# A change to a kernel

A Trainium2 kernel in Tile for eight cores. Each change is traced through the code before it is run; then its result is given, and at the end why.

## The inputs

From the reference program:

~~~python
D_MODEL = 1024
BATCH = 1
SEQ = 512
DEPTH = 1
D_MIX = D_MODEL
POOL_WIDTH = D_MIX // 4
POOL_WINDOWS = (2, 4, 8, 16)
POOL_GROUP = POOL_WIDTH // len(POOL_WINDOWS)
ATT_WIDTH = D_MIX - POOL_WIDTH
HEAD_DIM = 64
N_ATT_HEADS = ATT_WIDTH // HEAD_DIM
DILATED_GROUPS = ((128, 1), (512, 4), (2048, 16))
ATT_BLOCK = 128
N_BUCKETS = 32
MAX_DISTANCE = 2048
N_EXPERTS = 32
TOP_K = 4
D_FF = D_MODEL
SWIGLU_LIMIT = 7.0
SWIGLU_ALPHA = 1.702
MOE_BLOCK = 128
RMS_EPS = 1e-5
NEG_INF = -1e30
kernel_name = 'hybrid_pool_dilated_attn_moe'
_drawn_inputs = setup_float32
def setup_float32(seed: int = 0) -> dict:
    key = jax.random.key(0)
    ks = jax.random.split(key, 16)
    f32 = jnp.float32
    n_in = POOL_WIDTH + 3 * ATT_WIDTH
    nrm = lambda k, shape, scale: jax.random.normal(k, shape, f32) * scale
    return {
        'x': jax.random.normal(ks[0], (BATCH, SEQ, D_MODEL), f32),
        'norm1_g': 1.0 + nrm(ks[1], (DEPTH, D_MODEL), 0.05),
        'w_in': nrm(ks[2], (DEPTH, D_MODEL, n_in), D_MODEL ** -0.5),
        'pool_w': nrm(ks[3], (DEPTH, len(POOL_WINDOWS), POOL_GROUP, POOL_GROUP), POOL_GROUP ** -0.5),
        'pool_scale': 1.0 + nrm(ks[4], (DEPTH, POOL_WIDTH), 0.1),
        'rel_bias': nrm(ks[5], (N_BUCKETS, N_ATT_HEADS), 0.5),
        'w_out': nrm(ks[6], (DEPTH, D_MIX, D_MODEL), D_MIX ** -0.5),
        'norm2_g': 1.0 + nrm(ks[7], (DEPTH, D_MODEL), 0.05),
        'router_w': nrm(ks[8], (DEPTH, D_MODEL, N_EXPERTS), D_MODEL ** -0.5),
        'router_b': nrm(ks[9], (DEPTH, N_EXPERTS), 0.01),
        'w_gate_up': nrm(ks[10], (DEPTH, N_EXPERTS, D_MODEL, 2 * D_FF), D_MODEL ** -0.5),
        'b_gate_up': nrm(ks[11], (DEPTH, N_EXPERTS, 2 * D_FF), 0.02),
        'w_down': nrm(ks[12], (DEPTH, N_EXPERTS, D_FF, D_MODEL), D_FF ** -0.5),
        'b_down': nrm(ks[13], (DEPTH, N_EXPERTS, D_MODEL), 0.02),
        'final_g': 1.0 + nrm(ks[14], (D_MODEL,), 0.05),
    }
def setup_float32(seed=0):
    import zlib
    import numpy as np
    out = dict(_drawn_inputs(seed))
    spreads = {}
    factors = {'b_gate_up': 5.538, 'b_down': 6.299}
    for name, (base, spread) in spreads.items():
        noise = np.random.default_rng([zlib.crc32(name.encode()), seed]).standard_normal(out[name].shape)
        drawn = base * np.exp(spread * noise) if base else spread * noise
        out[name] = __import__('jax').numpy.asarray(drawn.astype(out[name].dtype))
    for name, factor in factors.items():
        out[name] = (out[name] * factor).astype(out[name].dtype)
    return out
def setup_inputs():
    return {k: jnp.asarray(v).astype(jnp.bfloat16) for k, v in setup_float32(0).items()}
~~~

## The kernel

This version passes the check below.

~~~python
import math
from contextlib import ExitStack
import ml_dtypes
import numpy as np
import concourse.bass as bass
import concourse.tile as tile
from concourse import mybir
from concourse.kernels.custom_comms.operand import get_peer_info
from concourse.libnrt import ArmIdentity
BF = mybir.dt.bfloat16
F32 = mybir.dt.float32
HF = mybir.dt.float16
ALU = mybir.AluOpType
ACT = mybir.ActivationFunctionType
AX = mybir.AxisListType
G8 = [list(range(8))]
CORES = ("core_a", "core_b", "hbm")
CAP = 64
EPS = 1e-5
NEG = -30000.0
WBUFS = 13
DEPTH = 4
N0, N1 = 18, 22
BUCKET_STARTS = [*range(16), 16, 22, 30, 40, 54, 73, 99, 134, 182, 246, 332, 450]
def input_shard_spec():
    return {
        "w_gate_up": (None, CORES, None, None),
        "b_gate_up": (None, CORES, None),
        "w_down": (None, CORES, None, None),
    }
def _bf(a):
    return np.asarray(a, np.float32).astype(ml_dtypes.bfloat16)
def _bias_rows():
    m = np.zeros((34, 640), np.float32)
    for j in range(639):
        delta = 511 - j
        if delta < 0:
            m[32, j] = NEG
            continue
        bucket = max(b for b, s in enumerate(BUCKET_STARTS) if s <= delta)
        m[bucket, j] = 1.0
        mult = (delta <= 128) + (delta % 4 == 0) + (delta % 16 == 0)
        if mult == 0:
            m[32, j] = NEG
        else:
            hi = float(_bf(math.log(mult)))
            m[32, j] = hi
            m[33, j] = math.log(mult) - hi
    return _bf(m)
def _pool_bands():
    out = np.zeros((8, 128, 3, 128), np.float32)
    for c in range(8):
        w = (2, 4, 8, 16)[c // 2]
        for s in range(128):
            for t in range(128):
                if 0 <= t - s < w:
                    out[c, s, 0, t] = 1.0 / min(t + 1, w)
                    out[c, s, 1, t] = 1.0 / w
                if t == s:
                    out[c, s, 0, t] -= 1.0
                    out[c, s, 1, t] -= 1.0
                if t + 128 - s < w:
                    out[c, s, 2, t] = 1.0 / w
    return _bf(out)
def _const_bf():
    eye = np.eye(128, dtype=np.float32)
    tri = np.zeros((128, 128), np.float32)
    one = np.zeros((128, 128), np.float32)
    for k in range(64):
        one[k, :] = 1.0
        for m in range(128):
            tri[k, m] = 1.0 if k < m % 64 else 0.0
    iota = np.broadcast_to(np.arange(1, CAP + 1, dtype=np.float32)[None], (128, CAP))
    return _bf(np.concatenate([eye, eye[::-1], tri, one, iota], axis=1))
def kernel(tc, ins, outs):
    with ExitStack() as es:
        _Kernel(tc, ins, outs, es).run()
class _Kernel:
    def __init__(self, tc, ins, outs, es):
        self.tc, self.nc, self.ins, self.out = tc, tc.nc, ins, outs[0]
        self.pool = es.enter_context(tc.sbuf_pool(name="main", bufs=1))
        self.wp = es.enter_context(tc.sbuf_pool(name="wts", bufs=1))
        self.psp = es.enter_context(tc.psum_pool(name="ps", bufs=1))
        self.drp = es.enter_context(tc.tile_pool(name="dr", bufs=1, space=bass.MemoryType.DRAM))
    def T(self, shape, dt, name, **kw):
        return self.pool.tile(shape, dt, name=name, **kw)
    def PS(self, dt=F32, last=False):
        return self.psp.tile([128, 512 if dt == F32 else 1024], dt, tag="pl" if last else "ps", bufs=1 if last else 7, name="ps")
    def run(self):
        with self.tc.manual_schedule(engines={mybir.EngineType.PE, mybir.EngineType.SP, mybir.EngineType.Pool}):
            self.body()
    def exchange(self, dst, src, **pattern):
        tc = self.tc
        with tc.collective(replica_groups=G8, shared_outs=[dst], sems=1) as cc:
            (s0,) = cc.sems
            inc = cc.remote_dma_broadcast_einops(dst, src, remote_sem=s0, **pattern)
            cc.wait_inc(s0, inc, acquire=[dst])
    def stream(self):
        ins = self.ins
        for i in range(16):
            e, j = divmod(i, 4)
            t = self.gu[e, j] = self.wp.tile([128, 8, 2, 256], BF, tag="w", bufs=WBUFS, name="gu")
            src = ins["w_gate_up"][0, e].rearrange("(k p) c -> p k c", p=128)
            for g in range(2):
                for kh in range(2):
                    yield self.wdma(t[:, 4 * kh:4 * kh + 4, g, :], src[:, 4 * kh:4 * kh + 4, g * 1024 + 256 * j:g * 1024 + 256 * j + 256])
        for i in range(8):
            q, e2 = divmod(i, 2)
            t = self.wp.tile([128, 2, 8, 256], BF, tag="w", bufs=WBUFS, name="wd")
            for ee in range(2):
                e = 2 * e2 + ee
                self.wd[q, e] = t[:, ee]
                src = ins["w_down"][0, e].rearrange("(f p) c -> p f c", p=128)
                for fh in range(2):
                    yield self.wdma(t[:, ee, 4 * fh:4 * fh + 4, :], src[:, 4 * fh:4 * fh + 4, q * 256:(q + 1) * 256])
    def weights(self, upto, after=None):
        while len(self.wq) < upto and next(self.wgen, None) is not None:
            if after is not None:
                self.dep(self.wq[-1], after.ins, "turn")
                after = None
    def dep(self, later, earlier, reason):
        self.tc.add_manual_dep(later, earlier.name, mybir.DependencyInfo(mybir.DependencyClass.Sync, mybir.DependencyReason.DATA), reason=reason)
    def wdma(self, dst, src):
        d = self.nc.sync.dma_start(out=dst, in_=src)
        if len(self.wq) >= DEPTH:
            self.dep(d.ins, self.wq[-DEPTH], "pace")
        self.wq.append(d.ins)
        return d
    def body(self):
        tc, nc, ins, out = self.tc, self.nc, self.ins, self.out
        T, PS = self.T, self.PS
        PE, DVE, SC, POOL, SP = nc.tensor, nc.vector, nc.scalar, nc.gpsimd, nc.sync
        self.gu, self.wd, self.wq, self.wgen = {}, {}, [], self.stream()
        SLOW = dict(allow_slow_non_contiguous=True)
        cbf_d = nc.inline_tensor(_const_bf(), name="cbf")
        oh_d = nc.inline_tensor(_bias_rows(), name="onehot")
        band_d = nc.inline_tensor(_pool_bands(), name="bands")
        def ids(eng):
            pid = eng.partition_id()
            grp = eng.snap(pid // 2)
            odd = eng.snap(pid % 2)
            return pid, grp, odd, eng.snap(grp * 3 + odd * 2), eng.snap(grp * 3 + 1)
        wz = T([128, 512], BF, "wz")
        DVE.memset(wz[:], 0.0)
        mhalf = T([128, 1], F32, "mhalf")
        POOL.memset(mhalf[:], -0.5)
        onesf = T([128, 128], F32, "onesf")
        POOL.memset(onesf[:], 1.0)
        lw = T([34, 2], BF, "lw")
        DVE.memset(lw[:], 1.0)
        cbf = T([128, 128 * 4 + CAP], BF, "cbf_s")
        SC.dma_start(out=cbf[:], in_=cbf_d[:, :])
        rowsb = T([8, 128], BF, "rowsb")
        SC.dma_start(out=rowsb[0:8, :], in_=ins["norm1_g"][0].rearrange("(k p) -> k p", p=128))
        xall = T([128, 4, 1024], BF, "xall", tag="s2")
        for i in range(4):
            SP.dma_start(out=xall[:, i, :], in_=ins["x"][0, i * 128:(i + 1) * 128, :])
        ident, flip, tri, ones = (cbf[:, 128 * n:128 * n + 128] for n in range(4))
        iota = cbf[:, 512:512 + CAP]
        wraw = T([128, 8, 416], BF, "wraw", tag="s4")
        win = ins["w_in"][0].rearrange("(k p) c -> p k c", p=128)
        pid, grp, odd, hA, hB = ids(SP)
        for o, src, n in ((0, hA * 64 + 256, 64), (64, hB * 64 + 256, 64), (128, hA * 64 + 1024, 64), (192, hB * 64 + 1024, 64),
                          (256, hA * 64 + 1792, 64)):
            SP.dma_start(out=wraw[:, :, o:o + n], in_=win[:, :, bass.ds(src, n)])
        ppid, pgrp, podd, pA, pB = ids(POOL)
        POOL.dma_start(out=lw[0:32, 0:1], in_=ins["rel_bias"][:, bass.ds(pA, 1)], **SLOW)
        POOL.dma_start(out=lw[0:32, 1:2], in_=ins["rel_bias"][:, bass.ds(pB, 1)], **SLOW)
        oh = T([34, 640], BF, "oh")
        POOL.dma_start(out=oh[:], in_=oh_d[:, :])
        identh = T([128, 128], HF, "identh")
        DVE.tensor_copy(identh[:], ident)
        identf = T([128, 128], F32, "identf")
        DVE.tensor_copy(identf[:], ident)
        pfill = PS(last=True)
        def fill(n, cols=512, bank=pfill):
            for _ in range(n):
                PE.matmul(bank[:, :cols], wz[:, 0:128], wz[:, :cols], start=True, stop=True)
        fill(6)
        g1c = T([128, 8], F32, "g1c")
        prow = PS(BF)
        pxT = [PS(BF) for _ in range(4)]
        ss = T([128, 4], F32, "ss")
        ms = T([128, 4], F32, "ms")
        rs = T([128, 4], F32, "rs1")
        diag = T([128, 4, 128], F32, "diag", tag="sgd")
        bline = self.drp.tile([2, 640], HF, name="bline")
        line = T([2, 640], HF, "line")
        for i in range(4):
            for k in range(8):
                PE.transpose(pxT[k // 2][:, (k % 2) * 512 + i * 128:(k % 2) * 512 + i * 128 + 128], xall[:, i, k * 128:(k + 1) * 128], ident)
            if i == 0:
                PE.transpose(prow[:, 0:8], rowsb[0:8, :], ident[0:8, 0:8])
                DVE.tensor_copy(g1c[:], prow[:, 0:8])
            junk = T([128, 1024], BF, "junk", bufs=2)
            if i == 2:
                DVE.scalar_tensor_tensor(junk[:], xall[:, i, :], 1.0, xall[:, i, :], op0=ALU.mult, op1=ALU.mult, accum_out=ss[:, i:i + 1])
            else:
                SC.activation(junk[:], xall[:, i, :], ACT.Square, accum_out=ss[:, i:i + 1])
            POOL.tensor_scalar(ms[:, i:i + 1], ss[:, i:i + 1], 1.0 / 1024.0, EPS, op0=ALU.mult, op1=ALU.add)
            POOL.tensor_tensor(rs[:, i:i + 1], ms[:, i:i + 1], mhalf[:], op=ALU.pow)
            POOL.tensor_scalar(diag[:, i, :], identf[:], rs[:, i:i + 1], None, op0=ALU.mult)
        for c0, n in ((0, 512), (512, 128)):
            ps = PS()
            PE.matmul(ps[0:2, :n], lw[:], oh[:, c0:c0 + n], start=True, stop=True)
            DVE.tensor_copy(line[:, c0:c0 + n], ps[0:2, :n])
        SP.dma_start(out=bline[:], in_=line[:])
        for o, src, n in ((320, hB * 64 + odd * 32 + 1792, 32), (352, grp * 64, 64)):
            SP.dma_start(out=wraw[:, :, o:o + n], in_=win[:, :, bass.ds(src, n)])
        self.weights(2)
        tab = T([128, 2, 512], HF, "tab")
        SP.dma_start(out=tab[:], in_=bass.AP(tensor=bline[:].tensor, offset=0, ap=[[1, 128], [640, 2], [1, 512]]))
        hT = T([128, 8, 512], HF, "hT", tag="s1")
        for k in range(8):
            pv = pxT[k // 2][:, (k % 2) * 512:(k % 2) * 512 + 512]
            if k % 2:
                SC.activation(hT[:, k, :], pv, ACT.Copy, scale=g1c[:, k:k + 1])
            else:
                DVE.tensor_scalar(hT[:, k, :], pv, g1c[:, k:k + 1], None, op0=ALU.mult)
        rows2 = T([72, 128], BF, "rows2")
        band = T([128, 3, 128], BF, "band")
        POOL.dma_start(out=band[:], in_=band_d[bass.ds(ppid, 1)].rearrange("a p b t -> p (a b) t"))
        plw = T([64, 32], BF, "plw")
        POOL.dma_start(out=plw[:], in_=ins["pool_w"][0][bass.ds(pgrp, 1), :, bass.ds(podd * 32, 32)].rearrange("a p d -> p (a d)"), **SLOW)
        pscb = T([128, 1], BF, "pscb")
        DVE.memset(pscb[:], 1.0)
        POOL.dma_start(out=pscb[96:128, :], in_=ins["pool_scale"][0, bass.ds(ppid * 32, 32)].rearrange("(p a) -> p a", a=1), **SLOW)
        psc = T([128, 1], F32, "psc")
        wo = T([128, 8, 1024], BF, "wo", tag="s3")
        wod = ins["w_out"][0]
        wo2 = wod[256:1024, :].rearrange("(p h c) n -> h c p n", p=4, h=3, c=64)
        wos = wo[:].rearrange("q (p o) n -> q p o n", o=2)
        SP.dma_start(out=wos[0:64, :, 0, :], in_=wo2[0])
        SP.dma_start(out=wos[0:64, :, 1, :], in_=wo2[2])
        SP.dma_start(out=wos[64:96, :, 0, :], in_=wo2[1, 0:32])
        SP.dma_start(out=wos[64:96, :, 1, :], in_=wo2[1, 32:64])
        SP.dma_start(out=wo[96:128, :, :], in_=wod[0:256, :].rearrange("(r c) n -> c r n", c=32))
        self.weights(N0)
        xo = T([128, 512], BF, "xo")
        g2b = T([128, 512], BF, "g2b")
        gfb = T([128, 512], BF, "gfb")
        for h in range(2):
            hs = slice(64 * h, 64 * h + 64)
            cs = slice(512 * h, 512 * h + 512)
            POOL.dma_start(out=xo[hs, :], in_=ins["x"][0, bass.ds(ppid * 64, 64), cs])
            POOL.dma_start(out=g2b[hs, :], in_=ins["norm2_g"][0, cs].partition_broadcast(64))
        rw = T([128, 8, 32], BF, "rw")
        POOL.dma_start(out=rows2[64:72, :], in_=ins["norm2_g"][0].rearrange("(k p) -> k p", p=128))
        POOL.dma_start(out=rows2[0:64, :], in_=ins["b_gate_up"][0].rearrange("e (f p) -> (e f) p", p=128))
        POOL.dma_start(out=rw[:], in_=ins["router_w"][0].rearrange("(k p) e -> p k e", p=128))
        rb = T([128, 32], BF, "rb")
        POOL.dma_start(out=rb[:], in_=ins["router_b"][0].partition_broadcast(128))
        bdn = T([32, 1024], BF, "bdn")
        POOL.dma_start(out=bdn[:], in_=ins["b_down"][0])
        for h in range(2):
            POOL.dma_start(out=gfb[64 * h:64 * h + 64, :], in_=ins["final_g"][512 * h:512 * h + 512].partition_broadcast(64))
        POOL.tensor_copy(psc[:], pscb[:])
        rec = T([128, 8, 64], HF, "rec")
        every = T([128, 8, 512], BF, "every", tag="s2")
        gall = T([128, 8, 4], BF, "gall")
        rall = T([128, 8, 1], F32, "rall")
        block = ExitStack()
        cc = block.enter_context(tc.collective(replica_groups=G8, shared_outs=[rec[:], every[:], gall[:], rall[:]], sems=4))
        qs = T([128, 512], BF, "qs")
        ks = T([128, 512], BF, "ks")
        psq, psk, prs = PS(), PS(), PS()
        fill(2)
        for k in range(8):
            PE.matmul(psq[:], wraw[:, k, 0:128], hT[:, k, :], start=k == 0, stop=k == 7)
            if k % 2:
                i = k // 2
                PE.matmul(prs[:, i * 128:(i + 1) * 128], onesf[:], diag[:, i, :], start=True, stop=True)
        rsb = T([128, 512], F32, "rsb", tag="hn", bufs=2)
        SC.copy(rsb[:], prs[:])
        for k in range(8):
            PE.matmul(psk[:], wraw[:, k, 128:256], hT[:, k, :], start=k == 0, stop=k == 7)
        DVE.scalar_tensor_tensor(qs[:], psq[:], 0.125, rsb[:], op0=ALU.mult, op1=ALU.mult)
        DVE.tensor_tensor(ks[:], psk[:], rsb[:], op=ALU.mult)
        mix = PS()
        items = [(i, h) for i in (3, 2, 1, 0) for h in range(2)]
        vu = T([128, 4, 160], HF, "vu")
        st = {}
        def scores(n):
            i, h = items[n]
            w = 128 * (i + 1)
            rows = slice(64 * h, 64 * h + 64)
            ps = PS()
            PE.matmul(ps[:, :w], qs[rows, i * 128:(i + 1) * 128], ks[rows, 0:w], start=True, stop=False)
            PE.matmul(ps[:, :w], flip, tab[:, h, 384 - 128 * i:512], start=False, stop=True)
            nm = T([128, 1], F32, "nm", bufs=4)
            DVE.tensor_reduce(nm[:], ps[:, :w], AX.X, ALU.max, negate=True)
            pr = T([128, 512], HF, "pr", bufs=4)
            ll = T([128, 1], F32, "ll", bufs=4)
            SC.activation(pr[:, :w], ps[:, :w], ACT.Exp, bias=nm[:], accum_out=ll[:])
            rl = T([128, 1], F32, "rl", bufs=4)
            DVE.reciprocal(rl[:], ll[:])
            DVE.tensor_scalar(pr[:, :w], pr[:, :w], rl[:], None, op0=ALU.mult)
            st[n] = pr
        def transposes(n):
            i, h = items[n]
            w = 128 * (i + 1)
            pr = st[n]
            pt = PS(HF)
            for j in range(i + 1):
                PE.transpose(pt[:, j * 128:(j + 1) * 128], pr[:, j * 128:(j + 1) * 128], identh[:])
            pts = T([128, 512], HF, "pts", bufs=3)
            (DVE.tensor_copy if h else SC.copy)(pts[:, :w], pt[:, :w])
            st[n] = pts
        def values(n):
            i, h = items[n]
            dv = slice(0, 64) if h == 0 else slice(64, 96)
            for j in range(i + 1):
                PE.matmul(mix[dv, i * 128:(i + 1) * 128], vu[:, j, dv], st[n][:, j * 128:(j + 1) * 128], start=j == 0, stop=j == i)
        mine = T([128, 8, 64], HF, "mine")
        mixv = mix[:].rearrange("p (s t) -> p s t", s=8)
        def evac(i):
            DVE.tensor_scalar(mine[:, 2 * i:2 * i + 2, :], mixv[:, 2 * i:2 * i + 2, :], psc[:], None, op0=ALU.mult)
        def vproj(ih):
            ps = PS()
            for ii in range(2):
                i = 2 * ih + ii
                for k in range(8):
                    PE.matmul(ps[:, ii * 160:ii * 160 + 160], hT[:, k, i * 128:(i + 1) * 128], wraw[:, k, 256:416], start=k == 0, stop=k == 7)
            DVE.tensor_tensor(vu[:, 2 * ih:2 * ih + 2, :], ps[:, 0:320].rearrange("p (a b) -> p a b", a=2),
                              rs[:, 2 * ih:2 * ih + 2].unsqueeze(2).to_broadcast([128, 2, 160]), op=ALU.mult)
        vproj(0)
        for n in range(2):
            scores(n)
        vproj(1)
        for n in range(2, 4):
            scores(n)
        psb = PS()
        for i in range(4):
            PE.matmul(psb[0:64, i * 128:(i + 1) * 128], vu[:, i, 96:160], band[:, 0 if i == 0 else 1, :], start=True, stop=i == 0)
            if i:
                PE.matmul(psb[0:64, i * 128:(i + 1) * 128], vu[:, i - 1, 96:160], band[:, 2, :], start=False, stop=True)
        pooled = T([64, 512], HF, "pooled")
        SC.copy(pooled[:], psb[0:64, :])
        for n in range(8):
            transposes(n)
            fill(2, 256)
            if n + 4 < 8:
                scores(n + 4)
            if n == 1:
                PE.matmul(mix[96:128, :], plw[:], pooled[:], start=True, stop=True, tile_position=(0, 96))
            if n:
                values(n - 1)
            if n in (2, 4, 6):
                evac(4 - n // 2)
        values(7)
        evac(0)
        fill(4)
        send0 = cc.remote_dma_broadcast_einops(rec[:], mine[:], remote_sem=cc.sems[0], rearrange="R P S F -> S P R F")
        cc.wait_inc(cc.sems[0], send0, acquire=[rec[:]])
        self.weights(N1, cc.last_trigger)
        pair = T([128, 2, 64], F32, "pair")
        POOL.tensor_tensor(pair[:, 0, :], identf[:, 0:64], identf[:, 64:128], op=ALU.add)
        POOL.tensor_scalar(pair[:, 0, :], pair[:, 0, :], 1.0 / 1024.0, None, op0=ALU.mult)
        POOL.tensor_copy(pair[:, 1, :], pair[:, 0, :])
        pairv = pair[:].rearrange("p a b -> p (a b)")
        prow = PS(BF)
        PE.transpose(prow[:, 0:72], rows2[:], ident[0:72, 0:72])
        cols = T([128, 72], F32, "cols")
        SC.copy(cols[:], prow[:, 0:72])
        upb = T([128, 4, 8], F32, "upb")
        POOL.tensor_scalar(upb[:], cols[:, 0:64].rearrange("p (e g f) -> p e g f", g=2, f=8)[:, :, 1, :], 1.0, None, op0=ALU.add)
        rwg = T([128, 8, 32], F32, "rwg")
        POOL.tensor_tensor(rwg[:], rw[:], cols[:, 64:72].unsqueeze(2).to_broadcast([128, 8, 32]), op=ALU.mult)
        px = [PS(), PS()]
        for c in range(2):
            for r in range(8):
                for h in range(2):
                    PE.matmul(px[c][64 * h:64 * h + 64, 0:256], rec[:, r, :], wo[:, r, 512 * h + 256 * c:512 * h + 256 * c + 256], start=r == 0, stop=False)
            PE.matmul(px[c][:, 0:256], ident, xo[:, 256 * c:256 * c + 256], start=False, stop=True)
        x2 = T([128, 512], F32, "x2")
        junk2 = T([128, 512], BF, "junk2")
        def rstd_of(cols_, name):
            pp = PS()
            for n_, c_ in enumerate(cols_):
                PE.matmul(pp[:, 0:1], pairv, c_, start=n_ == 0, stop=n_ == len(cols_) - 1)
            s2 = T([128, 1], F32, name + "m")
            DVE.tensor_scalar(s2[:], pp[:, 0:1], EPS, None, op0=ALU.add)
            r_ = T([128, 1], F32, name + "r")
            POOL.tensor_tensor(r_[:], s2[:], mhalf[:], op=ALU.pow)
            return r_
        s1 = T([128, 2], F32, "n2s")
        SC.activation(junk2[:, 0:256], px[0][:, 0:256], ACT.Square, accum_out=s1[:, 0:1])
        DVE.tensor_copy(x2[:, 0:256], px[0][:, 0:256])
        SC.activation(junk2[:, 256:512], px[1][:, 0:256], ACT.Square, accum_out=s1[:, 1:2])
        DVE.tensor_copy(x2[:, 256:512], px[1][:, 0:256])
        pxt = PS()
        for c in range(2):
            PE.transpose(pxt[:, c * 128:(c + 1) * 128], x2[:, c * 128:(c + 1) * 128], identf[:])
        rstd2 = rstd_of([s1[:, 0:1], s1[:, 1:2]], "n2")
        h2 = T([128, 512], BF, "h2")
        DVE.scalar_tensor_tensor(h2[:], x2[:], rstd2[:], g2b[:], op0=ALU.mult, op1=ALU.mult)
        send1 = cc.remote_dma_broadcast_einops(every[:], h2[:], remote_sem=cc.sems[1], repeat="R p f -> S p R f")
        for c in range(2, 4):
            PE.transpose(pxt[:, c * 128:(c + 1) * 128], x2[:, c * 128:(c + 1) * 128], identf[:])
        x2t = T([128, 512], F32, "x2t", tag="hn", bufs=2)
        SC.copy(x2t[:], pxt[:])
        plg = PS()
        for kk in range(8):
            h, c = kk // 4, kk % 4
            for dup in range(2):
                PE.matmul(plg[64 * dup:64 * dup + 64, 0:32], x2t[:, c * 128 + 64 * h:c * 128 + 64 * h + 64], rwg[:, kk, :], start=kk == 0, stop=kk == 7)
        lg = T([128, 32], F32, "lg")
        DVE.scalar_tensor_tensor(lg[:], plg[:, 0:32], rstd2[:], rb[:], op0=ALU.mult, op1=ALU.add)
        v8 = T([128, 8], F32, "v8")
        DVE.max(v8[:], lg[:])
        nv = T([128, 1], F32, "nv")
        DVE.tensor_scalar(nv[:], v8[:, 0:1], -1.0, None, op0=ALU.mult)
        ex = T([128, 32], F32, "ex")
        SC.activation(ex[:], lg[:], ACT.Exp, bias=nv[:])
        em = T([128, 32], F32, "em")
        es_ = T([128, 1], F32, "es_")
        DVE.scalar_tensor_tensor(em[:], lg[:], v8[:, 3:4], ex[:], op0=ALU.is_ge, op1=ALU.mult, accum_out=es_[:])
        er = T([128, 1], F32, "er")
        DVE.reciprocal(er[:], es_[:])
        gates = T([128, 8, 4], BF, "gates")
        DVE.tensor_scalar(gates[:], em[:].rearrange("p (s e) -> p s e", s=8), er[:], None, op0=ALU.mult)
        send2 = cc.remote_dma_broadcast_einops(gall[:], gates[:], remote_sem=cc.sems[2], rearrange="R P S F -> S P R F")
        cc.wait_inc(cc.sems[1], send1, acquire=[every[:]])
        cc.wait_inc(cc.sems[2], send2, acquire=[gall[:]])
        gates_sent = cc.last_trigger
        x2b = T([128, 512], F32, "x2b", tag="junk", bufs=2)
        fill(5)
        pgt = PS(BF)
        PE.transpose(pgt[0:32, 0:128], gates[:].rearrange("p s e -> p (s e)"), ident)
        gtt = T([32, 128], BF, "gtt")
        SC.copy(gtt[:], pgt[0:32, 0:128])
        pbd = PS()
        for h in range(2):
            PE.matmul(pbd[64 * h:64 * h + 64, :], gtt[:, 0:64], bdn[:, 512 * h:512 * h + 512], start=True, stop=True)
        DVE.tensor_tensor(x2b[:], pbd[:], x2[:], op=ALU.add)
        fill(3)
        msk = T([128, 8, 4], BF, "msk")
        DVE.tensor_scalar(msk[:], gall[:], 0.0, None, op0=ALU.is_gt)
        ppos = PS()
        PE.matmul(ppos[:, 0:32], tri[0:64, :], msk[0:64].rearrange("p r e -> p (r e)"), start=True, stop=False)
        for r in range(7):
            PE.matmul(ppos[:, 4 * (r + 1):32], ones[0:64, :], msk[0:64, r:r + 1, :].to_broadcast([64, 7 - r, 4]), start=False, stop=r == 6)
        fill(3)
        posm = T([128, 8, 4], BF, "posm")
        self.weights(4 * WBUFS, gates_sent)
        DVE.scalar_tensor_tensor(posm[:].rearrange("p r e -> p (r e)"), ppos[:, 0:32], 1.0, msk[:].rearrange("p r e -> p (r e)"), op0=ALU.add, op1=ALU.mult)
        def onehot(pos):
            P = T([128, 8, 4, CAP], BF, "P", tag="s4")
            for r, n in ((0, 1), (1, 1), (2, 2), (4, 2), (6, 2)):
                DVE.tensor_tensor(P[:, r:r + n].rearrange("p r e s -> p (r e) s"), iota.unsqueeze(1).to_broadcast([128, 4 * n, CAP]),
                                  pos[:, r:r + n, :].rearrange("p r e -> p (r e)").unsqueeze(2).to_broadcast([128, 4 * n, CAP]), op=ALU.is_equal)
            return P
        def gather(P):
            XT = T([128, 8, 4 * CAP], BF, "XT", tag="s1")
            for cc2 in range(2):
                pg = {(c, h): PS(last=cc2 == 1 and c + h == 4) for c in (2 * cc2, 2 * cc2 + 1) for h in range(2)}
                for r in range(8):
                    for c in (2 * cc2, 2 * cc2 + 1):
                        for h in range(2):
                            hs = slice(64 * h, 64 * h + 64)
                            PE.matmul(pg[c, h][:, 0:4 * CAP], every[hs, r, c * 128:(c + 1) * 128], P[hs, r].rearrange("p e s -> p (e s)"), start=r == 0, stop=r == 7)
                for lo, hi in ((0, CAP), (CAP, 4 * CAP)) if cc2 else ((0, 4 * CAP),):
                    for c, h in pg:
                        (SC.copy if h else DVE.tensor_copy)(XT[:, 4 * h + c, lo:hi], pg[c, h][:, lo:hi])
            return XT
        P = onehot(posm)
        XT = gather(P)
        posr = T([128, 8, 4], F32, "posr")
        DVE.scalar_tensor_tensor(posr[:].rearrange("p r e -> p (r e)"), ppos[:, 0:32], 1.0, msk[:].rearrange("p r e -> p (r e)"), op0=ALU.add, op1=ALU.mult)
        rounds = T([128, 1], F32, "rounds")
        top = T([128, 1], F32, "top")
        roundi = T([128, 1], mybir.dt.int32, "roundi")
        def count_rounds():
            pc = PS()
            PE.matmul(pc[:, 0:32], ones[0:64, :], msk[0:64].rearrange("p r e -> p (r e)"), start=True, stop=True)
            cnt = T([128, 4], F32, "cnt")
            DVE.tensor_reduce(cnt[:], pc[:, 0:32].rearrange("p (r e) -> p e r", r=8), AX.X, ALU.add)
            DVE.tensor_reduce(top[:], cnt[:], AX.X, ALU.max)
            DVE.tensor_scalar(rounds[:], top[:], float(CAP), None, op0=ALU.is_gt)
            for n in range(2, -(-512 // CAP)):
                DVE.scalar_tensor_tensor(rounds[:], top[:], float(n * CAP), rounds[:], op0=ALU.is_gt, op1=ALU.add)
            send3 = cc.remote_dma_broadcast_einops(rall[:], rounds[:], remote_sem=cc.sems[3], repeat="R p f -> S p R f")
            cc.wait_inc(cc.sems[3], send3, acquire=[rall[:]])
            block.close()
            DVE.tensor_reduce(top[:], rall[:].rearrange("p r f -> p (r f)"), AX.X, ALU.max)
            DVE.tensor_copy(roundi[:], top[:])
        def transposed(pv, gv, to, psl, col):
            pts = [PS(BF), PS(BF)]
            for r in range(8):
                hs = slice(64 * (r % 2), 64 * (r % 2) + 64)
                PE.transpose(pts[r % 2][0:CAP, (r // 2) * 64:(r // 2) * 64 + 64], pv(hs, r), ident[hs, hs])
            for r in range(8):
                hs = slice(64 * (r % 2), 64 * (r % 2) + 64)
                PE.matmul(psl[r % 2][0:CAP, col:col + 1], pv(hs, r), gv(hs, r), start=r < 2, stop=r >= 6)
            tv = to.rearrange("p (a b t) -> p b a t", b=2, t=64)
            for b in range(2):
                (SC.copy if b else DVE.tensor_copy)(tv[:, b], pts[b][0:CAP, 0:256].rearrange("p (a t) -> p a t", a=4))
        def slot_gates(to, psl, n):
            DVE.tensor_copy(to, psl[0][0:CAP, 0:n])
            DVE.tensor_tensor(to, to, psl[1][0:CAP, 0:n], op=ALU.add)
        def onehots(ee):
            if ee == 0:
                psl.extend((PS(last=True), PS()))
            transposed(lambda hs, r: P[hs, r, ee, :], lambda hs, r: gall[hs, r, ee:ee + 1], gat[0:CAP, ee, :], psl, ee)
            if ee == 3:
                slot_gates(gsl[0:CAP, :], psl, 4)
        gat = T([128, 4, 512], BF, "gat", tag="s5")
        gsl = T([128, 4], F32, "gsl")
        def gate_up(xt, gu, gbias, ubias, gs, us):
            for g in range(2):
                pgu = PS()
                for ff in range(2):
                    for k in range(8):
                        PE.matmul(pgu[:, ff * CAP:(ff + 1) * CAP], gu[:, k, g, ff * 128:(ff + 1) * 128], xt(k), start=k == 0, stop=k == 7)
                pv = pgu[:, 0:2 * CAP].rearrange("p (f s) -> p f s", f=2)
                if g == 0:
                    DVE.tensor_tensor(gs, pv, gbias.unsqueeze(2).to_broadcast([128, 2, CAP]), op=ALU.add)
                else:
                    for ff in range(2):
                        SC.activation(us[:, ff, :], pv[:, ff, :], ACT.Identity, bias=ubias[:, ff:ff + 1])
        def swiglu(gs, us, name):
            DVE.tensor_scalar(gs[:], gs[:], 7.0, None, op0=ALU.min)
            sg = T([128, 8, CAP], BF, "sg", tag="sgd")
            SC.activation(sg[:], gs[:], ACT.Sigmoid, scale=1.702)
            DVE.tensor_tensor(sg[:], sg[:], gs[:], op=ALU.mult)
            DVE.tensor_scalar(us[:], us[:], 8.0, -6.0, op0=ALU.min, op1=ALU.max)
            a = T([128, 8, CAP], BF, name)
            DVE.tensor_tensor(a[:], us[:], sg[:], op=ALU.mult)
            return a
        def preact():
            return T([128, 8, CAP], BF, "gs", bufs=2), T([128, 8, CAP], BF, "us", bufs=2)
        act = []
        psl = []
        def after(e, j):
            if e == 1:
                onehots(j)
            if e == 2 and j == 0:
                count_rounds()
            self.weights(4 * WBUFS + 16 * e + 4 * (j + 1))
        for e in range(4):
            gs, us = preact()
            for j in range(4):
                fs = slice(2 * j, 2 * j + 2)
                gate_up(lambda k: XT[:, k, e * CAP:(e + 1) * CAP], self.gu[e, j], cols[:, e * 16 + 2 * j:e * 16 + 2 * j + 2], upb[:, e, fs], gs[:, fs, :], us[:, fs, :])
                after(e, j)
            act.append(swiglu(gs, us, f"act{e}"))
        self.weights(96)
        x3 = T([128, 512], F32, "x3", tag="hn", bufs=2)
        s3 = T([128, 2], F32, "n3s")
        xg = T([128, 512], F32, "xg", tag="hn", bufs=2)
        px3 = None
        rs = T([128, 8, 8, 2, 64], BF, "rs", tag="s3")
        snd = [rs[:, q] for q in range(4)]
        rcv = [rs[:, 4 + q] for q in range(4)]
        sums = {}
        def presum(q, src):
            sums[q] = T([128, 2, 64], BF, "sm", bufs=2)
            half = T([128, 4, 128], F32, "half", tag="junk", bufs=2)
            rv = src.rearrange("p r k t -> p r (k t)")
            POOL.tensor_tensor(half[:], rv[:, 0:4, :], rv[:, 4:8, :], op=ALU.add)
            POOL.tensor_tensor(half[:, 0:2, :], half[:, 0:2, :], half[:, 2:4, :], op=ALU.add)
            POOL.tensor_tensor(sums[q][:].rearrange("p k t -> p (k t)"), half[:, 0, :], half[:, 1, :], op=ALU.add)
        def reduce(q):
            h, a = divmod(q, 2)
            hs = slice(64 * h, 64 * h + 64)
            cs = slice(256 * a, 256 * a + 256)
            if q < 3:
                sm = sums[q]
                for kk in range(2):
                    PE.matmul(px3[hs, 256 * a + 128 * kk:256 * a + 128 * kk + 128], sm[:, kk, :], ident, start=True, stop=True)
            else:
                for kk in range(2):
                    for r in range(8):
                        PE.matmul(px3[hs, 256 * a + 128 * kk:256 * a + 128 * kk + 128], rcv[q][:, r, kk, :], ident, start=r == 0, stop=r == 7)
            DVE.tensor_tensor(x3[hs, cs], px3[hs, cs], x2b[hs, cs], op=ALU.add)
            POOL.tensor_tensor(xg[hs, cs], x3[hs, cs], gfb[hs, cs], op=ALU.mult)
            SC.activation(junk2[hs, cs], x3[hs, cs], ACT.Square, accum_out=s3[hs, a:a + 1])
        def down(a, wt, gate, on_dve):
            py = PS()
            for f in range(8):
                PE.matmul(py[0:CAP, 0:256], a[:, f, :], wt[:, f, :], start=f == 0, stop=f == 7)
            yg = T([128, 256], BF, "yg", bufs=3)
            if on_dve:
                DVE.tensor_scalar(yg[0:CAP, :], py[0:CAP, 0:256], gate, None, op0=ALU.mult)
            else:
                SC.activation(yg[0:CAP, :], py[0:CAP, 0:256], ACT.Copy, scale=gate)
            return yg
        def combine(e, yg, po):
            for kk in range(2):
                PE.matmul(po[kk][:], yg[0:CAP, kk * 128:(kk + 1) * 128], gat[0:CAP, e, :], start=e == 0, stop=e == 3)
        def tokens(bank):
            return bank[:].rearrange("p (s t) -> p s t", s=8)
        def finish(q, e, yg, po):
            combine(e, yg, po)
            if e == 3:
                DVE.tensor_copy(snd[q][:, :, 0, :], tokens(po[0]))
                SC.copy(snd[q][:, :, 1, :], tokens(po[1]))
                self.exchange(rcv[q], snd[q], rearrange="R P S a b -> S P R a b")
        pend = None
        for q in range(4):
            po = [PS(), PS()]
            for e in range(4):
                yg = down(act[e], self.wd[q, e], gsl[0:CAP, e:e + 1], e % 2)
                if pend:
                    finish(*pend)
                pend = (q, e, yg, po)
                if q and e == 3:
                    presum(q - 1, rcv[q - 1])
                if q == 2 and e == 1:
                    px3 = PS(last=True)
                if q >= 2 and e == 1:
                    reduce(q - 2)
        finish(*pend)
        spare = PS()
        fill(2, bank=spare)
        reduce(2)
        n = nc.values_load(roundi[0:1, 0:1], min_val=0, max_val=-(-512 // CAP) - 1, skip_runtime_bounds_check_because="a count of thresholds passed")
        with tc.If(n > 0):
            for q in range(4):
                POOL.memset(snd[q], 0.0)
            with tc.For_i(0, n):
                DVE.tensor_scalar(posr[:], posr[:], -float(CAP), None, op0=ALU.add)
                with tc.For_i(0, 4) as e:
                    pe = T([128, 8], F32, "pe")
                    DVE.tensor_copy(pe[:].unsqueeze(2), posr[:, :, bass.ds(e, 1)])
                    ge = T([128, 8], BF, "ge")
                    DVE.tensor_copy(ge[:].unsqueeze(2), gall[:, :, bass.ds(e, 1)])
                    gb = T([128, 8], F32, "gb")
                    DVE.tensor_copy(gb[:], cols[:, bass.ds(e * 16, 8)])
                    ub = T([128, 8], F32, "ub")
                    DVE.tensor_copy(ub[:].unsqueeze(1), upb[:, bass.ds(e, 1), :])
                    Pe = T([128, 8, CAP], BF, "Pe", tag="s4")
                    DVE.tensor_tensor(Pe[:], iota.unsqueeze(1).to_broadcast([128, 8, CAP]), pe[:].unsqueeze(2).to_broadcast([128, 8, CAP]), op=ALU.is_equal)
                    Xe = T([128, 8, CAP], BF, "Xe", tag="s1")
                    with tc.For_i(0, 4) as c:
                        ec = T([128, 8, 128], BF, "ec", tag="sgd")
                        DVE.tensor_copy(ec[:], every[:, :, bass.ds(c * 128, 128)])
                        pg = [PS(), PS()]
                        for r in range(8):
                            for h in range(2):
                                hs = slice(64 * h, 64 * h + 64)
                                PE.matmul(pg[h][:, 0:CAP], ec[hs, r, :], Pe[hs, r, :], start=r == 0, stop=r == 7)
                        for h in range(2):
                            (SC.copy if h else DVE.tensor_copy)(Xe[:, bass.ds(c + 4 * h, 1), :], pg[h][:, 0:CAP].unsqueeze(1))
                    pslx = [PS(), PS()]
                    gate = T([128, 512], BF, "gatx", tag="s5")
                    gslx = T([128, 1], F32, "gslx")
                    transposed(lambda hs, r: Pe[hs, r, :], lambda hs, r: ge[hs, r:r + 1], gate[0:CAP, :], pslx, 0)
                    slot_gates(gslx[0:CAP, :], pslx, 1)
                    gs, us = preact()
                    with tc.For_i(0, 4) as j:
                        t = self.wp.tile([128, 8, 2, 256], BF, tag="w", bufs=WBUFS, name="gu")
                        for g in range(2):
                            SP.dma_start(out=t[:, :, g, :], in_=ins["w_gate_up"][0, bass.ds(e, 1), :, bass.ds(j * 256 + g * 1024, 256)].rearrange("a (k p) c -> p (a k) c", p=128))
                        fs = bass.ds(j * 2, 2)
                        gate_up(lambda k: Xe[:, k, :], t, gb[:, fs], ub[:, fs], gs[:, fs, :], us[:, fs, :])
                    ax = swiglu(gs, us, "act0")
                    with tc.For_i(0, 4) as q:
                        t = self.wp.tile([128, 2, 8, 256], BF, tag="w", bufs=WBUFS, name="wd")
                        SP.dma_start(out=t[:, 0], in_=ins["w_down"][0, bass.ds(e, 1), :, bass.ds(q * 256, 256)].rearrange("a (f p) c -> p (a f) c", p=128))
                        yg = down(ax, t[:, 0], gslx[0:CAP, :], True)
                        po = [PS(), PS()]
                        for kk in range(2):
                            PE.matmul(po[kk][:], yg[0:CAP, kk * 128:(kk + 1) * 128], gate[0:CAP, :], start=True, stop=True)
                            sv = rs[:, bass.ds(q, 1), :, kk, :].rearrange("p a s t -> p (a s) t")
                            DVE.tensor_tensor(sv, sv, tokens(po[kk]), op=ALU.add)
            for q in range(4):
                h, a = divmod(q, 2)
                hs, cs = slice(64 * h, 64 * h + 64), slice(256 * a, 256 * a + 256)
                self.exchange(rcv[0], snd[q], rearrange="R P S a b -> S P R a b")
                presum(q, rcv[0])
                px = PS()
                for kk in range(2):
                    PE.matmul(px[hs, 128 * kk:128 * kk + 128], sums[q][:, kk, :], ident, start=True, stop=True)
                to = x3 if q < 3 else x2b
                DVE.tensor_tensor(to[hs, cs], to[hs, cs], px[hs, 0:256], op=ALU.add)
                if q < 3:
                    POOL.tensor_tensor(xg[hs, cs], x3[hs, cs], gfb[hs, cs], op=ALU.mult)
                    SC.activation(junk2[hs, cs], x3[hs, cs], ACT.Square, accum_out=s3[hs, a:a + 1])
        fill(3, bank=PS())
        reduce(3)
        rstd3 = rstd_of([s3[:, 0:1], s3[:, 1:2]], "n3")
        y = T([128, 512], BF, "y")
        DVE.tensor_scalar(y[:, 0:256], xg[:, 0:256], rstd3[:], None, op0=ALU.mult)
        SC.activation(y[:, 256:512], xg[:, 256:512], ACT.Copy, scale=rstd3[:])
        fin = T([128, 8, 512], BF, "fin", tag="s2")
        oview = out[0].rearrange("(r t) (h c) -> h t r c", r=8, h=2)
        pa_of = {a.logical: a.pa for a in (ArmIdentity(k, n=128) for k in range(128))}
        with tc.collective(replica_groups=G8, shared_outs=[fin[:]], sems=3) as cc:
            for arm in tc.SwitchCoreId([mybir.EngineType.Pool, mybir.EngineType.SP, mybir.EngineType.Activation], n=128):
                rank = arm.logical % 8
                base = arm.logical - rank
                if rank:
                    peer = get_peer_info(arm.pa, pa_of[base])
                    cc.remote_dma(fin[:, rank, :], y[:], remote_sem=cc.sems[(rank - 1) // 3], pid=peer.peer_pid, routing_id=peer.peer_routing_id, dma_engine_mask=peer.peer_dma_mask)
                else:
                    cc.wait_entry_barrier(synchronizes=[fin[:]])
                    for h in range(2):
                        hs = slice(64 * h, 64 * h + 64)
                        (SP if h else SC).dma_start(out=oview[h, :, 0:1], in_=y[hs, :].unsqueeze(1))
                    for n in range(3):
                        ranks = range(3 * n + 1, min(3 * n + 4, 8))
                        total = sum(bin(get_peer_info(pa_of[base + r], arm.pa).peer_dma_mask).count("1") for r in ranks)
                        sl = slice(ranks[0], ranks[-1] + 1)
                        cc.wait_inc(cc.sems[n], total, acquire=[fin[:, sl, :]])
                        for h in range(2):
                            hs = slice(64 * h, 64 * h + 64)
                            (SP if h else SC).dma_start(out=oview[h, :, sl], in_=fin[hs, sl, :])
~~~

## The check

Each version is built for the chip and then run in the instruction-level simulator with its race detector on. The run must end, and the outputs must be finite and agree with the reference within bounds. A version can fail by a data race, a semaphore race, a deadlock, NaN or inf, wrong values, a read of memory that it has not written, or a refusal by the build. The simulator fills memory that was never written with NaN and refuses most reads of bytes that still belong to an earlier tile. Tile gives a tile its slot at its first write; tiles of one tag take their slots in the order in which the code first writes them, while other ready work may be reordered; a deadlock over slots is found when the kernel is built.

## Change 1, to the kernel above

~~~diff
--- before.py
+++ after.py
@@ -531,11 +531,14 @@
             return T([128, 8, CAP], BF, "gs", bufs=2), T([128, 8, CAP], BF, "us", bufs=2)
         act = []
         psl = []
+        more = []
         def after(e, j):
             if e == 1:
                 onehots(j)
             if e == 2 and j == 0:
                 count_rounds()
+            if e == 3 and j == 1:
+                more.append(nc.values_load(roundi[0:1, 0:1], min_val=0, max_val=-(-512 // CAP) - 1, skip_runtime_bounds_check_because="a count of thresholds passed"))
             self.weights(4 * WBUFS + 16 * e + 4 * (j + 1))
         for e in range(4):
             gs, us = preact()
@@ -614,21 +617,20 @@
         spare = PS()
         fill(2, bank=spare)
         reduce(2)
-        n = nc.values_load(roundi[0:1, 0:1], min_val=0, max_val=-(-512 // CAP) - 1, skip_runtime_bounds_check_because="a count of thresholds passed")
-        with tc.If(n > 0):
+        with tc.If(more[0] > 0):
             for q in range(4):
                 POOL.memset(snd[q], 0.0)
-            with tc.For_i(0, n):
+            with tc.For_i(0, more[0]):
                 DVE.tensor_scalar(posr[:], posr[:], -float(CAP), None, op0=ALU.add)
                 with tc.For_i(0, 4) as e:
                     pe = T([128, 8], F32, "pe")
                     DVE.tensor_copy(pe[:].unsqueeze(2), posr[:, :, bass.ds(e, 1)])
                     ge = T([128, 8], BF, "ge")
                     DVE.tensor_copy(ge[:].unsqueeze(2), gall[:, :, bass.ds(e, 1)])
-                    gb = T([128, 8], F32, "gb")
-                    DVE.tensor_copy(gb[:], cols[:, bass.ds(e * 16, 8)])
-                    ub = T([128, 8], F32, "ub")
-                    DVE.tensor_copy(ub[:].unsqueeze(1), upb[:, bass.ds(e, 1), :])
+                    gub = T([128, 2, 8], F32, "gub")
+                    DVE.tensor_copy(gub[:, 0, :], cols[:, bass.ds(e * 16, 8)])
+                    DVE.tensor_copy(gub[:, 1:2, :], upb[:, bass.ds(e, 1), :])
+                    gub = gub[:].rearrange("p g f -> p (g f)")
                     Pe = T([128, 8, CAP], BF, "Pe", tag="s4")
                     DVE.tensor_tensor(Pe[:], iota.unsqueeze(1).to_broadcast([128, 8, CAP]), pe[:].unsqueeze(2).to_broadcast([128, 8, CAP]), op=ALU.is_equal)
                     Xe = T([128, 8, CAP], BF, "Xe", tag="s1")
@@ -643,18 +645,22 @@
                         for h in range(2):
                             (SC.copy if h else DVE.tensor_copy)(Xe[:, bass.ds(c + 4 * h, 1), :], pg[h][:, 0:CAP].unsqueeze(1))
                     pslx = [PS(), PS()]
-                    gate = T([128, 512], BF, "gatx", tag="s5")
+                    ovx = T([128, 512 + 16 * CAP], BF, "ovx", tag="s5")
+                    gate = ovx[:, 0:512]
                     gslx = T([128, 1], F32, "gslx")
                     transposed(lambda hs, r: Pe[hs, r, :], lambda hs, r: ge[hs, r:r + 1], gate[0:CAP, :], pslx, 0)
                     slot_gates(gslx[0:CAP, :], pslx, 1)
-                    gs, us = preact()
-                    with tc.For_i(0, 4) as j:
-                        t = self.wp.tile([128, 8, 2, 256], BF, tag="w", bufs=WBUFS, name="gu")
-                        for g in range(2):
-                            SP.dma_start(out=t[:, :, g, :], in_=ins["w_gate_up"][0, bass.ds(e, 1), :, bass.ds(j * 256 + g * 1024, 256)].rearrange("a (k p) c -> p (a k) c", p=128))
-                        fs = bass.ds(j * 2, 2)
-                        gate_up(lambda k: Xe[:, k, :], t, gb[:, fs], ub[:, fs], gs[:, fs, :], us[:, fs, :])
-                    ax = swiglu(gs, us, "act0")
+                    gux = ovx[:, 512:512 + 16 * CAP].rearrange("p (f s) -> p f s", s=CAP)
+                    with tc.For_i(0, 8) as j:
+                        t = self.wp.tile([128, 2, 8, 256], BF, tag="w", bufs=WBUFS, name="gux")
+                        SP.dma_start(out=t[:, 0], in_=ins["w_gate_up"][0, bass.ds(e, 1), :, bass.ds(j * 256, 256)].rearrange("a (k p) c -> p (a k) c", p=128))
+                        pgu = PS()
+                        for ff in range(2):
+                            for k in range(8):
+                                PE.matmul(pgu[:, ff * CAP:(ff + 1) * CAP], t[:, 0, k, ff * 128:(ff + 1) * 128], Xe[:, k, :], start=k == 0, stop=k == 7)
+                        DVE.tensor_tensor(gux[:, bass.ds(j * 2, 2), :], pgu[:, 0:2 * CAP].rearrange("p (f s) -> p f s", f=2),
+                                          gub[:, bass.ds(j * 2, 2)].unsqueeze(2).to_broadcast([128, 2, CAP]), op=ALU.add)
+                    ax = swiglu(gux[:, 0:8, :], gux[:, 8:16, :], "act0")
                     with tc.For_i(0, 4) as q:
                         t = self.wp.tile([128, 2, 8, 256], BF, tag="w", bufs=WBUFS, name="wd")
                         SP.dma_start(out=t[:, 0], in_=ins["w_down"][0, bass.ds(e, 1), :, bass.ds(q * 256, 256)].rearrange("a (f p) c -> p (a f) c", p=128))
~~~

### Trace

1. The hunks, in the diff's order.
 - `more = []`, and in `after` at `e == 3 and j == 1` a `values_load` of `roundi[0:1, 0:1]`. This is the old load, moved from after `reduce(2)`.
 - `tc.If(more[0] > 0)` and `tc.For_i(0, more[0])` use that value.
 - `gb` and `ub` become one tile `gub` [128, 2, 8] F32, with its name rebound to a [128, 16] view.
 - `gatx` [128, 512] under tag `s5` becomes `ovx` [128, 512 + 1024]. `gate` is its first 512 columns and `gux` the remaining 1024, viewed as [128, 16, 64].
 - The `preact()` pair and the four-trip loop with two DMAs become an eight-trip loop with one DMA. It uses tile `gux` [128, 2, 8, 256] under tag `w`, one PSUM bank `pgu` and one DVE add.
 - `swiglu` receives two slices of `gux`.

2. Who writes `roundi` before the moved load? `count_rounds()` runs at `e == 2 and j == 0` and ends in `DVE.tensor_copy(roundi[:], top[:])`. The load is traced at e = 3, j = 1, seven calls of `after` later. The writer is therefore traced first, and the read-after-write edge is recorded by Tile. No later line writes `roundi`, so an early read gets the final value.

3. Can the earlier load close a cycle? PE, SP and Pool keep code order, so any of them taking part stalls at the load until `rall` has arrived from all eight cores.
 - PE: a core's contribution needs `pc`, a matmul issued at e = 2, j = 0, ahead of the load in PE order. Every core reaches it without the load.
 - Pool: `send3`, its `wait_inc` and `block.close()` are all traced ahead of the load. Whichever engine the builder uses for the trigger, that work precedes the load in code order.

4. SP deserves numbers, because weight DMAs behind a stalled SP could starve PE. The stream has 16·4 + 8·4 = 96 DMAs. `after(2, 2)` calls `self.weights(52 + 32 + 12)`, which is 96, so every weight DMA is issued before the load at (3, 1). The last of the 24 tiles, index 23, takes the slot of index 10, `gu[2, 2]`. The matmuls of that tile precede `after(2, 2)`. SP therefore reaches its load with nothing behind it that PE needs in order to get there.

5. Does the value survive until `tc.If`? Between load and use come the rest of e = 3, the four `exchange` calls, `presum` and `reduce`. No printed line rewrites what `values_load` returned; it was already an ordinary value used for both the condition and the loop bound. Register allocation across the exchanges happens in unseen builder code. The extra live range is one value per engine, and the printed lines show no shortage. All cores take the same branch, because `top` is a maximum over `rall`, which every core receives.

6. `gub`: the first copy has output `gub[:, 0, :]` [128, 8] and input `cols[:, bass.ds(e * 16, 8)]` [128, 8]. The second has [128, 1, 8] on both sides. All 16 columns are written before the view is read. For e = 3 the source is columns 48..55 of `cols`, within the 64 bias columns. `upb` keeps its +1, made earlier by Pool. Flattened, columns 0..7 are gate biases and 8..15 are up biases plus one.

7. Does the eight-trip index agree with the weight layout? The old columns were `j * 256 + g * 1024`, with j in 0..3. The new ones are `j * 256`.
 - j = 0: columns 0..255, `gux` rows 0..1, biases 0..1.
 - j = 4: columns 1024..1279, rows 8..9, biases 8..9; this was g = 1, j = 0.
 - j = 7: columns 1792..2047, rows 14..15, biases 14..15.
 Everything stays within 2048 and 16, and all sixteen rows are written. `gux[:, 0:8, :]` is gate and `gux[:, 8:16, :]` is up, the order in which `swiglu(gs, us, ...)` takes them.

8. The tile `t`: only `t[:, 0]` is written, [128, 8, 256]. The matmuls read only `t[:, 0, k, ff * 128:...]`, so the unwritten half `t[:, 1]` is never touched. Bytes per partition are 2·8·256·2 = 8192, equal to the other tiles of tag `w`. The source view becomes [128, 8, 256] after `(k p) c -> p (a k) c`, and the destination matches.

9. `pgu`: two groups, columns 0..63 and 64..127 of one bank. The second group's start clears the has-written bits of the whole bank, as the Trainium skill's PSUM page states. Group ff = 0 has already stopped after its eighth matmul, and only bits are cleared, not data. The sums stand. DVE then reads one PSUM tensor and one SBUF broadcast, which respects that page's limit of one PSUM tensor input, and writes BF to SBUF. The up half formerly went through an ACT Identity with bias; the add gives the same quantity.

10. Does `ovx` fit `s5`, and can it land on live bytes? It takes 1536·2 = 3072 bytes, against 4·512·2 = 4096 for `gat`. The last reads of `gat` are the combines in `finish(*pend)` for q = 3, e = 3, traced before the `If`, so Tile releases the slot on those. The first write of `ovx` is inside `transposed`, filling `gate[0:CAP]`. Readers of `gate` use `gate[0:CAP, :]` only, so partitions 64..127 of that part are never read. `gux` columns are written on all 128 partitions.

11. Do `gate` and `gux` overlap inside the tile? `gate` ends at column 511 and `gux` starts at 512. In `transposed`, `to.rearrange("p (a b t) -> p b a t", b=2, t=64)` splits 512 into 4·2·64, which still holds on the slice.

12. `swiglu` applies `gs[:]` to views instead of tiles. Indexing views again is already used, as in `snd[q][:, :, 0, :]`. Shapes are [128, 8, 64] for `gs`, `us`, `sg` and `act0`. Its in-place clamps write `gux`, and Tile sees the overlaps with the dynamic writes of the preceding loop. Tag `sgd` passes from `ec`, whose last reads are the gather matmuls, to `sg`. `act[0]` was last read by `down` before the `If`.

13. The removed block took its two DMAs and four ACT adds with it. No hand-written wait or semaphore belonged to them, because Tile makes every edge there. Across trips of the j loop, the back edge is a full barrier, so slot reuse of `t` and `pgu` is ordered.

14. Weighing: the riskiest new access is the early `values_load`. It is closed by `DVE.tensor_copy(roundi[:], top[:])` being traced at e = 2, and by the weight stream having ended at `after(2, 2)`. Next is the dynamic slicing of `gux`, closed by the index table in step 7. The residual doubt is unseen builder behaviour about a value held across collectives. The forecast is that the version passes.

Verdict before the run: it passes the check (chance of passing: 84 in 100).

### Result

The version passed the check.

## Why change 1 passed

A near version deadlocked:

~~~text
concourse.bass_interp.DeadlockException: Deadlock detected!
Tile gux_2005 (needed by I-2006, BassTileLoopBlock from kernel.py::653) is waiting for a slot of tag 's2' of pool 'main' (bufs=1); all of that tag's slots are held by every_292.
If the tiles on a line above must be live at the same time, raise bufs= for their tag or give some of them another tag.
Core 0, ins I-2038, InstTensorScalarPtr from kernel.py::522 deadlocked waiting for instruction I-2037, InstTensorTensor from kernel.py::660 to complete in instruction I-2038
[cut]
~~~

From that version to this one:

~~~diff
--- before.py
+++ after.py
@@ -646,9 +646,10 @@
                             (SC.copy if h else DVE.tensor_copy)(Xe[:, bass.ds(c + 4 * h, 1), :], pg[h][:, 0:CAP].unsqueeze(1))
                     pslx = [PS(), PS()]
-                    gate = T([128, 512], BF, "gatx", tag="s5")
+                    ovx = T([128, 512 + 16 * CAP], BF, "ovx", tag="s5")
+                    gate = ovx[:, 0:512]
                     gslx = T([128, 1], F32, "gslx")
                     transposed(lambda hs, r: Pe[hs, r, :], lambda hs, r: ge[hs, r:r + 1], gate[0:CAP, :], pslx, 0)
                     slot_gates(gslx[0:CAP, :], pslx, 1)
-                    gux = T([128, 16, CAP], BF, "gux", tag="s2")
+                    gux = ovx[:, 512:512 + 16 * CAP].rearrange("p (f s) -> p f s", s=CAP)
                     with tc.For_i(0, 8) as j:
                         t = self.wp.tile([128, 2, 8, 256], BF, tag="w", bufs=WBUFS, name="gux")
~~~

The place most likely to break is the slot that `gux` takes inside the overflow loop. Here it lies in `ovx`, `tag="s5"`, a single-buffer tag whose earlier holder is `gat`. The last reads of `gat` are the `combine` matmuls under `finish(*pend)`, traced before `with tc.If(more[0] > 0)`, so the slot comes free without anything in the loop. `gate` keeps columns 0..511 and `gux` takes 512..1535: 3072 bytes a partition against 4096 for `gat`.

The near version wrote `gux` under `tag="s2"`. The message says that `gux_2005`, needed by the loop block I-2006, waits for a slot of `s2` with bufs=1, held by `every_292`. `every` is still read by `DVE.tensor_copy(ec[:], every[:, :, bass.ds(c * 128, 128)])`, inside the same loops, the one over `e` and the outer `tc.For_i(0, more[0])`. Its release therefore comes only after those loops, while the loops cannot go on without `gux`. I-2038 waiting for I-2037 is then the consequence: the clamp in `swiglu` waits for the bias add that writes `gux`.

The rule comes from the message: two tiles of a one-slot tag cannot be live together. The deadlock gave no program, so nothing of the near version reaches a chip. The passing version on a chip: not run.

The trace in hindsight. The forecast was right. Step 10 decided it: it asked whether `ovx` could land on live bytes of `s5` and closed it with the `combine` reads before the `If`. Step 14 nevertheless ranked the early `values_load` as riskiest.

Step 2 is false in "seven calls of `after` later": from (2, 0) to (3, 1) there are five, (2, 1), (2, 2), (2, 3), (3, 0), (3, 1). Step 13 is false in "four ACT adds": the old block issued two per trip, eight over four trips.

Step 5 rested on unseen register allocation; the pass settles that doubt for the build and the simulator.

To carry over. When a tile first written inside a loop is given a one-slot tag, check that any earlier holder of the tag written before the loop also has its last access, read or write, before the loop; a holder written before the loop and still read or written in it blocks it.
